# A change to a kernel

A Trainium2 kernel in Tile. Each change is traced through the code before it is run; then its result is given, and at the end why.

## The inputs

From the reference program:

~~~python
D_MODEL = 1024
BATCH = 1
SEQ = 256
DEPTH = 2
N_EVEN = (DEPTH + 1) // 2
N_ODD = DEPTH // 2
ALPHA = (2.0 * DEPTH) ** 0.25
BETA = (8.0 * DEPTH) ** -0.25
LN_EPS = 1e-5
POOL_WINDOWS = (2, 4, 8, 16)
POOL_GROUPS = len(POOL_WINDOWS)
POOL_CH = D_MODEL // 8
POOL_WIDTH = POOL_GROUPS * POOL_CH
HEAD_DIM = 64
N_Q_HEADS = D_MODEL // 128
N_KV_HEADS = 2
Q_GROUP = N_Q_HEADS // N_KV_HEADS
ATTN_WIDTH = N_Q_HEADS * HEAD_DIM
KV_WIDTH = N_KV_HEADS * HEAD_DIM
WINDOW = 128
BLOCK = 128
EVEN_IN = POOL_WIDTH + ATTN_WIDTH + 2 * KV_WIDTH
EVEN_MIX = POOL_WIDTH + ATTN_WIDTH
CHUNK = 128
SG_WIDTH = D_MODEL
SG_GROUPS = 8
SG_CH = SG_WIDTH // SG_GROUPS
D_FF = ((8 * D_MODEL // 3 + 127) // 128) * 128
N_EXPERTS = 8
TOP_K = 2
D_FF_EXPERT = 7 * D_MODEL // 2
kernel_name = "hybrid_pool_swa_gmlp_moe_deepnorm_adaln"
_first_inputs = setup_inputs
_narrow_inputs = setup_inputs
~~~

The reference program's inputs, by name, type and shape:

~~~text
x: float32 [1, 256, 1024]
c: float32 [1, 1024]
ada_w: float32 [2, 1024, 6144]
ada_b: float32 [2, 6144]
ln_g: float32 [2, 2, 1024]
ln_b: float32 [2, 2, 1024]
ev_w_in: float32 [1, 1024, 1280]
ev_pool_w: float32 [1, 4, 128, 128]
ev_pool_scale: float32 [1, 512]
ev_sink: float32 [1, 8]
ev_w_out: float32 [1, 1024, 1024]
od_w_in: float32 [1, 1024, 2048]
od_sg_ln_g: float32 [1, 1024]
od_sg_ln_b: float32 [1, 1024]
od_w_s: float32 [1, 8, 128, 128]
od_b_s: float32 [1, 8, 128]
od_w_out: float32 [1, 1024, 1024]
ffn_w_gate: float32 [1, 1024, 2816]
ffn_w_up: float32 [1, 1024, 2816]
ffn_w_down: float32 [1, 2816, 1024]
moe_w_router: float32 [1, 1024, 8]
moe_w_gate: float32 [1, 8, 1024, 3584]
moe_w_up: float32 [1, 8, 1024, 3584]
moe_w_down: float32 [1, 8, 3584, 1024]
~~~

## The kernel

This version passes the check below. Parts that the changes do not touch are left out, as marked.

~~~python
import math
import concourse.bass as bass
from concourse import masks, mybir
F32 = mybir.dt.float32
F32R = mybir.dt.float32r
I32 = mybir.dt.int32
AF = mybir.ActivationFunctionType
ALU = mybir.AluOpType
AX = mybir.AxisListType
P = 128
D = 1024
KD = D // P
S = 256
NT = S // P
ALPHA = (2.0 * 2) ** 0.25
EPS = 1e-5
DFF = 2816
NFB = DFF // P
FE = 3584
NFE = FE // 512
NE = 8
WINDOWS = (2, 4, 8, 16)
BIG = 1e33
def trunk(tc, x, c, ada_w, ada_b, ln_g, ln_b, ev_w_in, ev_pool_w, ev_pool_scale, ev_sink, ev_w_out,
          od_w_in, od_sg_ln_g, od_sg_ln_b, od_w_s, od_b_s, od_w_out, ffn_w_gate, ffn_w_up, ffn_w_down,
          moe_w_router, moe_w_gate, moe_w_up, moe_w_down, out):
    nc = tc.nc
    V, A, G, T = nc.vector, nc.scalar, nc.gpsimd, nc.tensor
    PSUM = bass.MemoryType.PSUM
    from contextlib import ExitStack
    es = ExitStack()
    ENG = mybir.EngineType
    es.enter_context(tc.manual_schedule(engines={ENG.SP}))
    in_order = es.enter_context(ExitStack())
    in_order.enter_context(tc.manual_schedule(engines={ENG.DVE, ENG.PE, ENG.Activation, ENG.Pool}))
    pool = lambda name, bufs, **kw: es.enter_context(tc.tile_pool(name=name, bufs=bufs, **kw))
    NW = 30
    ROOM = 5
    wp = pool("wp", NW)
    cst = pool("cst", 1)
    t4 = pool("t4", 2)
    sml = pool("sml", 2)
    w_in0 = ev_w_in[0]
    w_out0 = ev_w_out[0]
    def cols(w, c0, n, k0=0, nk=KD):
        return w[k0 * P:(k0 + nk) * P, c0:c0 + n].rearrange("(k p) n -> p k n", p=P)
    def rows(w, r0, nr=2):
        return w[r0:r0 + nr * P, :].rearrange("(k p) n -> p k n", p=P)
    def wtile(dt, name):
        return wp.tile([P, 1024], dt, tag="w", name=name)
    class Stream:
        AHEAD = 8
        AGE = 3
        def __init__(self):
            self.halves = []
            self.units = []
            self.made = 0
            self.ready = 0
            self.parts = {}
            self.raw = {}
            self.loaded = 0
            self.live = 0
            self.eager = False
            self.beats = 0
            self.todo = []
            self.gets = 0
            self.late = []
            self.ends = []
        def add(self, src, on_g=False, n=2):
            k = src.shape[1] // n
            self.units.append(range(len(self.halves), len(self.halves) + n))
            for i in range(n):
                self.halves.append((src[:, i * k:(i + 1) * k], on_g))
        def load(self):
            src, _ = self.halves[self.loaded]
            raw = wtile(F32, "raw").rearrange("p (k n) -> p k n", k=src.shape[1])
            nc.sync.dma_start(raw, src)
            self.raw[self.loaded] = raw
            self.loaded += 1
            self.live += 1
        def fill(self, room=ROOM):
            while self.live < NW - room and self.loaded < len(self.halves):
                self.load()
        def advance(self, n=1, lo=None):
            for _ in range(n):
                self.step(lo)
        def step(self, lo):
            if self.loaded == self.made:
                self.load()
            i = self.made
            self.made += 1
            raw = self.raw.pop(i)
            _, on_g = self.halves[i]
            if callable(on_g):
                on_g(raw)
                self.live -= 1
            else:
                self.ready += 1
                hi, lo_ = (wtile(F32R, n).rearrange("p (k n) -> p k n", k=raw.shape[1]) for n in ("hi", "lo"))
                A.activation(hi, raw, AF.Copy)
                (lo or (G if on_g else V)).tensor_tensor(lo_, raw, hi, op=ALU.subtract)
                self.parts[i] = hi, lo_
                self.live += 1
            if self.eager:
                self.fill()
        def prefetch(self):
            while self.ready < self.AHEAD and self.made < self.ends[0] and self.live < NW - 1:
                self.advance()
        def phase_end(self):
            self.ends.append(len(self.halves))
        def ensure(self, i):
            while self.made < i:
                self.advance()
            self.flush()
        def finish(self, n):
            for _ in range(n):
                self.late.pop(0)[1]()
        def flush(self, age=0):
            while self.late and self.late[0][0] + age <= self.gets:
                self.late.pop(0)[1]()
        def soon(self, n, fn):
            self.todo.append((self.beats + n, fn))
        def beat(self):
            self.beats += 1
            due = [fn for at, fn in self.todo if at <= self.beats]
            self.todo = [it for it in self.todo if it[0] > self.beats]
            for fn in due:
                fn()
        def get(self):
            unit = self.units[self.gets]
            self.gets += 1
            self.flush(self.AGE)
            for i in unit:
                while i not in self.parts:
                    self.advance()
                hi, lo = self.parts.pop(i)
                self.ready -= 1
                self.prefetch()
                for kk in range(hi.shape[1]):
                    yield hi[:, kk, :], lo[:, kk, :]
                self.live -= 2
                if self.eager:
                    self.fill()
                self.beat()
    st = Stream()
    mod = {}
    ada_end = {}
    def add_ada(l, j, spread=0, start=False, on_pe=()):
        part, c0 = divmod(j, 2)
        acc = {}
        def colsum(w, v):
            ps, i = acc["ps"], acc["n"]
            acc["n"] += 1
            for b in range(4):
                T.matmul(ps[:, i * 4 + b:i * 4 + b + 1], lhsT=w[:, b * P:(b + 1) * P], rhs=v, start=True, stop=True)
        def begin():
            if start:
                acc["ps"], acc["n"] = psum_a[0](), 0
            if len(st.late) > 2:
                st.late.pop(0)[1]()
            a = acc["a"] = accp[0].tile([P, 512], F32, tag="acc", name="acc", bufs=3)
            if part in (2, 5):
                for b in range(4):
                    r = l * 48 + j * 4 + b
                    G.tensor_scalar(a[:, b * P:(b + 1) * P], adab_rows, ident[:, r:r + 1], None, op0=ALU.mult)
        def work(h, raw):
# ... lines 167 to 169 left out
            for kk in range(2):
                k = h * 2 + kk
                w, v = raw[:, kk, :], cond[:, k:k + 1]
                if k in on_pe:
                    colsum(w, v)
                elif k >= KD - spread:
                    A.activation(w, w, AF.Copy, scale=v)
                    G.tensor_tensor(a, w, a, op=ALU.add)
                elif k == 0 and part not in (2, 5):
                    V.tensor_scalar(a, w, v, None, op0=ALU.mult)
                else:
                    V.scalar_tensor_tensor(a, w, v, a, op0=ALU.mult, op1=ALU.add)
            if h == 3:
                st.late.append((st.gets, finish))
        def finish():
            if part in (2, 5):
                ps = psum_a[0]()
                if c0 == 0:
                    mod[l, part] = t4.tile([P, D], F32, tag="gt", name="gt")
                T.matmul(ps, lhsT=ones, rhs=acc["a"], start=True, stop=True)
                A.activation(mod[l, part][:, c0 * 512:(c0 + 1) * 512], ps, AF.Copy, bias=1.0)
                return
            if c0 == 0:
                mod[l, part] = cst.tile([P, KD], F32, name=f"mod{l}{part}")
            if start:
                colsum(acc["a"], ones[:, 0:1])
                ps = sml.tile([P, 4], F32, tag="cols", name="cols")
                V.tensor_reduce(ps, acc["ps"][:, 0:4 * acc["n"]].rearrange("p (i b) -> p b i", b=4), op=ALU.add, axis=AX.X)
            else:
                ps = psum_a[0]()
                tr = accp[0].tile([P, 512], F32, tag="acct", name="acct", bufs=1)
                V.transpose(tr, acc["a"])
                quad = sml.tile([P, 4, 4], F32, tag="quad", name="quad")
                V.tensor_reduce(quad, tr.rearrange("p (m q b) -> p m q b", q=4, b=32), op=ALU.add, axis=AX.X)
                for q in range(4):
                    T.matmul(ps[q * 32:q * 32 + 32, 0:4], lhsT=fold32, rhs=quad[:, :, q], start=True, stop=True)
            bc = adab[:, l * 48 + j * 4:l * 48 + j * 4 + 4]
            V.scalar_tensor_tensor(mod[l, part][:, c0 * 4:c0 * 4 + 4], ps[:, 0:4], float(part in (1, 4)), bc,
                                   op0=ALU.add, op1=ALU.add)
        v = ada_w[l].rearrange("(p k) n -> p k n", k=KD)
        for h in range(4):
            st.halves.append((v[:, h * 2:h * 2 + 2, j * 512:(j + 1) * 512], lambda raw, h=h: work(h, raw)))
        ada_end[l, j] = len(st.halves)
    for q in range(2):
        add_ada(0, q, start=True, on_pe=() if q else (2, 5))
        add_ada(0, 2 + q, start=True, on_pe=() if q else (2, 5))
        w = [cols(w_in0, 1024, 256, q * 4, 4), cols(w_in0, 512, 512, q * 4, 4)]
        for i in (1, 0) if q == 0 else (0, 1):
            st.add(w[i], n=i + 1)
        st.add(cols(w_in0, 0, 512, q * 4, 4))
    st.add(rows(w_out0, 0))
    for j in (4, 5, 6, 7):
        add_ada(0, j, spread=4)
    for j in range(1, 4):
        st.add(rows(w_out0, j * 256))
    for j in (8, 9):
        add_ada(0, j, spread=2)
    st.phase_end()
    ADA = (0, 1, 1, 1, 2, 1, 1, 2, 1, 1, 1)
    rest = [(0, 10), (0, 11)] + [(1, j) for j in range(12)]
    for g in range(NFB // 2 + 1):
        if g < NFB // 2:
            st.add(cols(ffn_w_gate[0], g * 256, 256))
            st.add(cols(ffn_w_up[0], g * 256, 256))
            for _ in range(ADA[g]):
                add_ada(*rest.pop(0))
        if g:
            st.add(rows(ffn_w_down[0], g * 256 - 256), True)
    st.phase_end()
    for nh in range(2):
        for k0 in (0, 4):
            st.add(cols(od_w_in[0], D + nh * 512, 512, k0, 4))
    for j in range(4):
        st.add(cols(od_w_in[0], j * 256, 256))
        if rest:
            add_ada(*rest.pop(0))
    for j in range(4):
        st.add(rows(od_w_out[0], j * 256))
    assert not rest
    st.phase_end()
    def gu_units(e, f):
        for w in (moe_w_gate, moe_w_up):
            for k0 in (0, 4):
                st.add(cols(w[0, e], f * 512, 512, k0, 4))
    def d_units(e, f):
        for j in range(2):
            st.add(rows(moe_w_down[0, e], f * 512 + j * 256))
    steps = [(e, f) for e in range(NE) for f in range(NFE)]
    for i, (e, f) in enumerate(steps):
# ... lines 259 to 264 left out
    def mm3(ps, l, r, start, stop):
        T.matmul(ps, lhsT=l[0], rhs=r[0], start=start, stop=False)
        T.matmul(ps, lhsT=l[0], rhs=r[1], start=False, stop=False)
        last_mm[0] = T.matmul(ps, lhsT=l[1], rhs=r[0], start=False, stop=stop).ins
    ct = cst.tile([P, KD], F32, name="ct")
    A.dma_start(ct, c.rearrange("o (p k) -> p (o k)", k=KD))
    adab_rows = cst.tile([P, P], F32, name="adab_rows")
    V.memset(adab_rows, 0.0)
    A.dma_start(adab_rows[0:96, :], ada_b.rearrange("l (j p) -> (l j) p", p=P))
    cond = cst.tile([P, KD], F32, name="cond")
    A.activation(cond, ct, AF.Silu)
    ident = cst.tile([P, P], F32, name="ident")
    masks.make_identity(nc, ident)
    ones = cst.tile([P, P], F32, name="ones")
    V.memset(ones, 1.0)
    fold32 = cst.tile([P, 32], F32, name="fold32")
    V.tensor_reduce(fold32, ident.rearrange("p (q a) -> p a q", q=4), op=ALU.add, axis=AX.X)
    mhalf = cst.tile([P, 1], F32, name="mhalf")
    V.memset(mhalf, -0.5)
    NR = 32 + 32 + 4
    colt = cst.tile([P, NR], F32, name="colt")
    adab = cst.tile([P, 96], F32, name="adab")
    lncol = lambda i, l, j: colt[:, i * 32 + (l * 2 + j) * 8: i * 32 + (l * 2 + j) * 8 + 8]
    def bcast_row(row_ap, tag):
        bt = t4.tile([P, D], F32, tag=tag, name=tag, bufs=1)
        G.dma_start(bt, row_ap.to_broadcast([P, D]))
        return bt
    psum_a = [None]
    accp = [None]
    def fold(ml, part, l, j, name):
        st.ensure(ada_end[ml, part * 2 + 3])
        sh, sc = mod[ml, part], mod[ml, part + 1]
        sa = cst.tile([P, KD], F32, name=name + "sa")
        sb = cst.tile([P, KD], F32, name=name + "sb")
        G.tensor_tensor(sa, lncol(0, l, j), sc, op=ALU.mult)
        G.tensor_tensor(sb, lncol(1, l, j), sc, op=ALU.mult)
        G.tensor_tensor(sb, sb, sh, op=ALU.add)
        return sa, sb
    def layer_norm_stats(src, nch=2):
        s6 = sml.tile([P, nch, 6], F32, tag="s6", name="s6")
        for i in range(nch):
            V.bn_stats(s6[:, i, :], src[:, i * 512:(i + 1) * 512])
        mv = sml.tile([P, 2], F32, tag="mv", name="mv")
        V.bn_aggr(mv, s6)
        return rstd_of(mv)
    last_pow = [None]
    def rstd_of(mv):
        ve = sml.tile([P, 1], F32, tag="ve", name="ve")
        V.tensor_scalar(ve, mv[:, 1:2], EPS, None, op0=ALU.add)
        rs = sml.tile([P, 1], F32, tag="rs", name="rs")
        last_pow[0] = G.tensor_tensor(rs, ve, mhalf, op=ALU.pow).ins
        return mv[:, 0:1], rs
    def at_once(stages):
        for _ in stages:
            pass
    xt = [t4.tile([P, D], F32, tag="x", name=f"x{t}") for t in range(NT)]
    with ExitStack() as ph:
        ppool = lambda name, bufs, **kw: ph.enter_context(tc.tile_pool(name=name, bufs=bufs, **kw))
        t8 = ppool("t8", 4)
        accp[0] = ppool("accp", 1)
        hp = ppool("hp", 2)
        psy = ppool("psy", 4, space=PSUM)
        psa = ppool("psa", 4, space=PSUM)
        def hi_lo(dst_hi, dst_lo, src):
            a = A.activation(dst_hi, src, AF.Copy).ins
            return a, V.tensor_tensor(dst_lo, src, dst_hi, op=ALU.subtract).ins
        def sl2(pair, f):
            return tuple(f(p_) for p_ in pair)
        consts = t4.tile([P, 4, S], F32, tag="lng", name="consts", bufs=1)
        attn = t4.tile([P, 4, S], F32, tag="gt", name="attn")
# ... lines 335 to 337 left out
        for t in range(NT):
            n0, d0 = negd[t], dist[t]
            G.iota(n0, pattern=[[1, S]], base=-t * P, channel_multiplier=-1, allow_small_or_imprecise_dtypes=True)
            G.tensor_scalar(d0, n0, -1.0, None, op0=ALU.mult)
            V.tensor_tensor(d0, d0, n0, op=ALU.max)
            G.tensor_scalar(n0, d0, 128.0, -BIG, op0=ALU.is_gt, op1=ALU.mult)
            G.tensor_tensor(n0, n0, d0, op=ALU.subtract)
        bank = lambda: psa.tile([P, 512], F32, tag="a", name="bank")
        bank_y = lambda: psy.tile([P, 512], F32, tag="y", name="bank_y")
        sums = bank_y()
        ada_banks = (sums[:, i * 16:i * 16 + 16] for i in range(4))
        psum_a[0] = lambda: next(ada_banks)
        hh = t8.tile([P, KD, S], F32R, tag="t8", name="hh")
        hl = t8.tile([P, KD, S], F32R, tag="t8", name="hl")
        h = (hh, hl)
        def load_x(q):
            for t in range(NT):
                nc.sync.dma_start(xt[t][:, q * 512:q * 512 + 512], x[0, t * P:(t + 1) * P, q * 512:q * 512 + 512])
        def x_T(t, q):
            tp = bank().rearrange("p (k n) -> p k n", k=4)
            for k in range(4):
                T.transpose(tp[:, k, :], xt[t][:, (q * 4 + k) * P:(q * 4 + k + 1) * P], ident)
            return tp
        def modulate_x(src, q):
            hf = [hp.tile([P, 4, P], F32, tag="hf", name="hf") for _ in range(NT)]
            for k in range(4):
                kk = q * 4 + k
                sh, sc = mod[0, 0][:, kk:kk + 1], mod[0, 1][:, kk:kk + 1]
                A.activation(hf[0][:, k, :], src[0][:, k, :], AF.Identity, scale=sc, bias=sh)
                V.tensor_scalar(hf[1][:, k, :], src[1][:, k, :], sc, sh, op0=ALU.mult, op1=ALU.add)
            for t in range(NT):
                hi_lo(hh[:, q * 4:q * 4 + 4, t * P:(t + 1) * P], hl[:, q * 4:q * 4 + 4, t * P:(t + 1) * P], hf[t])
        psq = [bank_y().rearrange("p (j s) -> p j s", j=2) for i in range(2)]
        pskv = bank_y().rearrange("p (t n) -> p t n", t=2)
        psp = [bank() for t in range(NT)]
        def warm(n):
            for _ in range(n):
                T.matmul(sums[:, P:2 * P], lhsT=ones, rhs=ident, start=True, stop=True)
        def q_half(q):
            for k, w in enumerate(st.get()):
                kk = q * 4 + k
                for j in range(4):
                    mm3(psq[j // 2][:, j % 2, :], sl2(w, lambda a: a[:, j * P:(j + 1) * P]), sl2(h, lambda a: a[:, kk, :]),
                        kk == 0 and j % 2 == 0, kk == KD - 1 and j % 2 == 1)
        def kv_half(q):
            for k, w in enumerate(st.get()):
                kk = q * 4 + k
                for t in range(NT):
                    mm3(pskv[:, t, :], sl2(h, lambda a: a[:, kk, t * P:(t + 1) * P]), w, kk == 0 and t == 0, kk == KD - 1 and t == NT - 1)
        def pool_half(q):
            for k, w in enumerate(st.get()):
                kk = q * 4 + k
                for t in range(NT):
                    mm3(psp[t], sl2(h, lambda a: a[:, kk, t * P:(t + 1) * P]), w, kk == 0, kk == KD - 1)
                if k == 1:
                    yield
        sc = [None] * NT
        sms = [None] * NT
        def scores(t, banks):
            s_t = t8.tile([P, 2048], F32, tag="t8", name="scores").rearrange("p (h s) -> p h s", h=8)
            for j0 in (0, 2):
                ps = [banks[j0 // 2]().rearrange("p (j s) -> p j s", j=2) for b in range(2)]
                for j in range(2):
                    for b in range(2):
                        T.matmul(ps[b][:, j, :], lhsT=qT[j0 + j][b * 64:b * 64 + 64, t * P:(t + 1) * P],
                                 rhs=kT[b * 64:b * 64 + 64, j0 // 2, :], start=True, stop=True)
                for j in range(2):
                    for b in range(2):
                        hd = 2 * (j0 + j) + b
                        V.scalar_tensor_tensor(s_t[:, hd, :], negd[t], 2.0 ** -(hd + 1), ps[b][:, j, :],
                                               op0=ALU.mult, op1=ALU.add)
            sc[t] = s_t
        def softmax_max(t):
            m = sml.tile([P, 8], F32, tag="m", name="m")
            V.tensor_reduce(m, sc[t], op=ALU.max, axis=AX.X)
            V.tensor_tensor(m, m, sink, op=ALU.max)
            nm = sml.tile([P, 8], F32, tag="nm", name="nm")
            V.tensor_scalar(nm, m, -1.0, None, op0=ALU.mult)
            es_ = sml.tile([P, 8], F32, tag="es", name="es_")
            V.tensor_tensor(es_, sink, m, op=ALU.subtract)
            sms[t] = nm, es_
        def softmax_exp(t):
            nm, es_ = sms[t]
            sm = sml.tile([P, 8], F32, tag="sm", name="sm")
            A.activation(es_, es_, AF.Exp)
            for hd in range(8):
                A.activation(sc[t][:, hd, :], sc[t][:, hd, :], AF.Exp, bias=nm[:, hd:hd + 1],
                             accum_out=sm[:, hd:hd + 1])
            sms[t] = sm, es_
        def attend(t, copy):
            po = psa.tile([P, 8, 64], F32, tag="a", name="po")
            prT = [None] * 4
            def turned(j):
                tp = psa.tile([P, 2, 2, P], F32, tag="a", name="tpp")
                for b in range(2):
                    for s2 in range(2):
                        T.transpose(tp[:, b, s2, :], sc[t][:, 2 * j + b, s2 * P:(s2 + 1) * P], ident)
                prT[j] = t4.tile([P, 2, 2, P], F32, tag=("lng", "lnb")[j % 2], name="prT", bufs=1)
                copy(prT[j], tp)
            turned(0)
            for j in range(4):
                if j < 3:
                    turned(j + 1)
                for b in range(2):
                    for s2 in range(2):
                        T.matmul(po[:, 2 * j + b, :], lhsT=prT[j][:, b, s2, :], rhs=vt[:, s2, j // 2 * 64:j // 2 * 64 + 64],
                                 start=s2 == 0, stop=s2 == 1)
            sm, es_ = sms[t]
            V.tensor_tensor(sm, sm, es_, op=ALU.add)
            V.reciprocal(sm, sm)
            o = hp.tile([P, 8, 64], F32, tag="hf", name="o")
            V.tensor_tensor(o, po, sm.unsqueeze(2).to_broadcast([P, 8, 64]), op=ALU.mult)
            return o
        def attended(t, o):
            tp = psa.tile([P, 4, P], F32, tag="a", name="tpo")
            o = o.rearrange("p (k h) d -> p k (h d)", k=4)
            for k in range(4):
                T.transpose(tp[:, k, :], o[:, k, :], ident)
            sl = slice(4, 8), slice(t * P, (t + 1) * P)
            A.activation(yh[:, sl[0], sl[1]], tp, AF.Copy)
            V.tensor_tensor(yl[:, sl[0], sl[1]], tp, yh[:, sl[0], sl[1]], op=ALU.subtract)
        def out_proj(src):
            y = [[psy.tile([P, 512], F32, tag="y", name="y") for _ in range(2)] for _ in range(NT)]
            yield y
            def add(ks, ts=range(NT)):
                for t in ts:
                    for n in range(2):
                        for kk, w in ks:
                            mm3(y[t][n], sl2(src, lambda a: a[:, kk, t * P:(t + 1) * P]),
                                sl2(w, lambda a: a[:, n * 512:(n + 1) * 512]), kk == 0, kk == KD - 1)
            for u in range(2):
                for k, w in enumerate(st.get()):
                    add([(u * 2 + k, w)])
                    yield
            ws = list(zip(range(4, 8), list(st.get()) + list(st.get())))
            for t in range(NT):
                add(ws, (t,))
                if t == 0:
                    yield
        st.AHEAD, st.AGE = 0, 99
        tp = bank()
        T.transpose(tp[:, 0:96], adab_rows[0:96, :], ident[0:96, 0:96])
        V.tensor_copy(adab, tp[:, 0:96])
        st.advance(4)
        load_x(0)
        st.advance(1)
        st.flush()
        xT = [x_T(t, 0) for t in range(NT)]
        st.advance(3)
        st.advance(2, G)
        st.flush()
        modulate_x(xT, 0)
        st.advance(1, V)
        warm(4)
        q_half(0)
        st.advance(1, V)
        st.advance(1, G)
        kv_half(0)
        pool = pool_half(0)
        next(pool)
        rows_t = t4.tile([NR, P], F32, tag="lnb", name="rows_t", bufs=1)
        G.dma_start(rows_t[0:32, :], ln_g.rearrange("l j (k p) -> (l j k) p", p=P))
        G.dma_start(rows_t[32:64, :], ln_b.rearrange("l j (k p) -> (l j k) p", p=P))
        G.dma_start(rows_t[64:68, :], ev_pool_scale[0].rearrange("(k p) -> k p", p=P))
        sink = cst.tile([P, 8], F32, name="sink")
        G.dma_start(sink, ev_sink[0:1, :].to_broadcast([P, 8]))
        held = hp.tile([P, 8, P], F32, tag="r", name="held", bufs=1)
        wpool = held[:, 0:4, :]
        vt = held[:, 4:6, :]
        G.dma_start(wpool, ev_pool_w[0].rearrange("g c d -> c g d"))
        bs = cst.tile([8, P], F32, name="bs")
        G.dma_start(bs, od_b_s[0])
        wr = cst.tile([P, KD, NE], F32, name="wr")
        G.dma_start(wr, moe_w_router[0].rearrange("(k p) e -> p k e", p=P))
        band = [wtile(F32, "band").rearrange("p (g t n) -> p g t n", g=2, t=2) for _ in range(2)]
        for g, w in enumerate(WINDOWS):
            r = w // 2
# ... lines 515 to 519 left out
            for t in range(NT):
                G.tensor_scalar(band[g // 2][:, g % 2, t, :], dist[t], float(r), None, op0=ALU.is_le)
                G.tensor_tensor(band[g // 2][:, g % 2, t, :], band[g // 2][:, g % 2, t, :], cn, op=ALU.mult)
                G.tensor_tensor(band[g // 2][:, g % 2, t, t * P:(t + 1) * P], band[g // 2][:, g % 2, t, t * P:(t + 1) * P], ident,
                                op=ALU.subtract)
        next(pool, 0)
        st.advance(2)
        load_x(1)
        st.advance(2)
        st.eager = True
        xT = [x_T(t, 1) for t in range(NT)]
        st.advance(4)
        st.advance(1)
        st.flush()
        modulate_x(xT, 1)
        warm(12)
        st.advance(2)
        kv_half(1)
        kf = hp.tile([P, NT, 2, 2, 64], F32, tag="hf", name="kf")
        for t in range(NT):
            V.tensor_copy(kf[:, t], pskv[:, t, 0:P].rearrange("p (b d) -> p b d", b=2).unsqueeze(2).to_broadcast([P, 2, 2, 64]))
            A.activation(vt[:, t, :], pskv[:, t, P:2 * P], AF.Copy)
        q_half(1)
        st.advance(2)
        ps = bank()
        for t in range(NT):
            for b in range(2):
                T.transpose(ps[:, b * S + t * P:b * S + (t + 1) * P], kf[:, t, b].rearrange("p j d -> p (j d)"), ident)
        qall = t4.tile([P, 4, S], F32, tag="z", name="qall")
        qT = [qall[:, j, :] for j in range(4)]
        for i in range(2):
            A.activation(qall[:, 2 * i:2 * i + 2, :], psq[i], AF.Copy, scale=0.125)
        V.tensor_copy(kT, ps.rearrange("p (b s) -> p b s", b=2))
        ps = bank()
        T.transpose(ps[:, 0:NR], rows_t, ident[0:NR, 0:NR])
        V.tensor_copy(colt, ps[:, 0:NR])
        pool = pool_half(1)
        next(pool)
        st.advance(6)
        scores(0, (bank, bank_y))
        next(pool, 0)
        pt = t4.tile([P, NT, 512], F32, tag="z", name="pt")
        for t in range(NT):
            A.activation(pt[:, t, :], psp[t], AF.Copy)
        softmax_max(0)
        softmax_exp(0)
        scores(1, (bank_y, bank_y))
        psum_a[0] = bank
        softmax_max(1)
        st.advance(2)
        yh = t8.tile([P, KD, S], F32R, tag="t8", name="yh")
        yl = t8.tile([P, KD, S], F32R, tag="t8", name="yl")
        psg = []
        def pooled(g):
            ps = psa.tile([P, 512], F32, tag="a", name="psg")
            for t in range(NT):
                T.matmul(ps[:, 0:S], lhsT=pt[:, t, g * P:(g + 1) * P], rhs=band[g // 2][:, g % 2, t, :],
                         start=t == 0, stop=t == NT - 1)
            pd = hp.tile([P, S], F32, tag="hf", name="pd")
            A.activation(pd, ps[:, 0:S], AF.Copy)
            psg.append((ps, pd))
        def mixed(g):
            ps, pd = psg[g]
            T.matmul(ps[:, S:2 * S], lhsT=wpool[:, g, :], rhs=pd, start=True, stop=True)
            scale = colt[:, 64 + g:65 + g]
            A.activation(yh[:, g, :], ps[:, S:2 * S], AF.Copy, scale=scale)
            V.scalar_tensor_tensor(yl[:, g, :], ps[:, S:2 * S], scale, yh[:, g, :], op0=ALU.mult, op1=ALU.subtract)
        pooled(0)
        for g in range(4):
            if g < 3:
                pooled(g + 1)
            mixed(g)
        st.advance(2)
        softmax_exp(1)
        proj = out_proj((yh, yl))
        y = next(proj)
        o = [attend(0, V.tensor_copy)]
        st.advance(4)
        next(proj)
        attended(0, o[0])
        st.finish(2)
        next(proj)
        st.advance(2)
        o.append(attend(1, A.copy))
        st.advance(4)
        next(proj)
        attended(1, o[1])
        next(proj)
        st.advance(4)
        next(proj)
        st.finish(2)
        st.advance(8)
        at_once(proj)
        earlier = cst.tile([P, NE, NE], F32, name="earlier")
        G.iota(earlier, pattern=[[1, NE], [-1, NE]], base=0, channel_multiplier=0, allow_small_or_imprecise_dtypes=True)
        G.tensor_scalar(earlier, earlier, 0.0, None, op0=ALU.is_gt)
        upto = cst.tile([P, P], F32, name="upto")
        G.iota(upto, pattern=[[1, P]], base=0, channel_multiplier=-1, allow_small_or_imprecise_dtypes=True)
        G.tensor_scalar(upto, upto, 0.0, None, op0=ALU.is_ge)
        slot = cst.tile([P, P], F32, name="slot")
        G.iota(slot, pattern=[[1, P]], base=0, channel_multiplier=0, allow_small_or_imprecise_dtypes=True)
        def keep_warm(n):
            ps = psa.tile([P, 512], F32, tag="a", name="idle")
            for _ in range(n):
                T.matmul(ps[:, 0:P], lhsT=ones, rhs=ident, start=True, stop=True)
        def norm_modulate(y, gt, sa, sb, keep=None):
            if keep is None:
                hh, hl = (t8.tile([P, KD, S], F32R, tag="t8", name=n) for n in ("hh", "hl"))
            z = [t4.tile([P, D], F32, tag="z", name="z", bufs=2) for _ in range(NT)]
            def stats(t):
                s6 = sml.tile([P, 2, 6], F32, tag="s6", name="s6")
                for h in range(2):
                    sl = slice(h * 512, h * 512 + 512)
                    V.tensor_tensor(z[t][:, sl], y[t][h], gt[:, sl], op=ALU.mult)
                    V.scalar_tensor_tensor(z[t][:, sl], xt[t][:, sl], ALPHA, z[t][:, sl], op0=ALU.mult, op1=ALU.add)
                    V.bn_stats(s6[:, h, :], z[t][:, sl])
                mv = sml.tile([P, 2], F32, tag="mv", name="mv")
                V.bn_aggr(mv, s6)
                return rstd_of(mv)
            def transposed(t, q):
                tp = psa.tile([P, 4, P], F32, tag="a", name="tp")
                for k in range(4):
                    T.transpose(tp[:, k, :], z[t][:, (q * 4 + k) * P:(q * 4 + k + 1) * P], ident)
                return tp
            def affine(tp, t, q, eng):
                sl = slice(q * 4, q * 4 + 4), slice(t * P, (t + 1) * P)
                hf = keep[:, sl[0], sl[1]] if keep is not None else hp.tile([P, 4, P], F32, tag="hf", name="hf")
                for k in range(4):
                    kk = q * 4 + k
                    if eng is V:
                        V.tensor_scalar(hf[:, k, :], tp[:, k, :], sa[:, kk:kk + 1], sb[:, kk:kk + 1],
                                        op0=ALU.mult, op1=ALU.add)
                    else:
                        A.activation(hf[:, k, :], tp[:, k, :], AF.Identity, scale=sa[:, kk:kk + 1], bias=sb[:, kk:kk + 1])
                if keep is None:
                    A.activation(hh[:, sl[0], sl[1]], hf, AF.Copy)
                    return lambda: V.tensor_tensor(hl[:, sl[0], sl[1]], hf, hh[:, sl[0], sl[1]], op=ALU.subtract)
                return lambda: None
            mu, rs = stats(0)
            nb = sml.tile([P, 1], F32, tag="nb", name="nb")
            G.tensor_scalar(nb, mu, -1.0, rs, op0=ALU.mult, op1=ALU.mult)
            for h in range(2):
                sl = slice(h * 512, h * 512 + 512)
                A.activation(z[0][:, sl], z[0][:, sl], AF.Identity, scale=rs, bias=nb)
            tps = [transposed(0, q) for q in range(2)]
            lows = [affine(tp, 0, q, A) for q, tp in enumerate(tps)]
            mu, rs = stats(1)
            for h in range(2):
                sl = slice(h * 512, h * 512 + 512)
                V.tensor_scalar(z[1][:, sl], z[1][:, sl], mu, rs, op0=ALU.subtract, op1=ALU.mult)
            for fn in lows:
                fn()
            if keep is None:
                st.ends.pop(0)
                st.advance(1, G)
            keep_warm(12)
            tps = [transposed(1, q) for q in range(2)]
            lows = [affine(tp, 1, q, (A, V)[q]) for q, tp in enumerate(tps)]
            for fn in lows:
                fn()
            if keep is None:
                st.prefetch()
                keep_warm(4)
                return z, (hh, hl)
            return z, None
        def next_x(z, l, j):
            gr = bcast_row(ln_g[l, j:j + 1, :], "lng")
            br = bcast_row(ln_b[l, j:j + 1, :], "lnb")
            for t in range(NT):
                xt[t] = t4.tile([P, D], F32, tag="x", name="x")
                G.tensor_tensor(xt[t], z[t], gr, op=ALU.mult)
                G.tensor_tensor(xt[t], xt[t], br, op=ALU.add)
        del st.AHEAD, st.AGE
        sa, sb = fold(0, 3, 0, 0, "f0")
        z, h = norm_modulate(y, mod[0, 2], sa, sb)
        next_x(z, 0, 0)
        y = [[psy.tile([P, 512], F32, tag="y", name="y") for _ in range(2)] for _ in range(NT)]
        acts = [t8.tile([P, 2, 2, S], F32R, tag="t8", name="acts") for _ in range(2)]
        NG = NFB // 2
        def ffn_gu(g):
            pss = [psa.tile([P, 2, S], F32, tag="a", name="psgu") for _ in range(2)]
            sg = [hp.tile([P, S], F32, tag="hf", name="sg") for _ in range(2)]
            for i in range(2):
                for k, w in enumerate(st.get()):
                    for b in range(2):
# ... lines 705 to 712 left out
        def ffn_down(g):
            act = [(acts[g % 2][:, b, 0, :], acts[g % 2][:, b, 1, :]) for b in range(2)]
            if g < NG - 1:
                for b, w in enumerate(st.get()):
                    for t in range(NT):
                        for n in range(2):
                            mm3(y[t][n], sl2(act[b], lambda a: a[:, t * P:(t + 1) * P]),
                                sl2(w, lambda a: a[:, n * 512:(n + 1) * 512]), g == 0 and b == 0, False)
                return
            ws = list(st.get())
# ... lines 723 to 735 left out
        sgg = bcast_row(od_sg_ln_g[0:1, :], "lng")
        sgb = bcast_row(od_sg_ln_b[0:1, :], "lnb")
        wst = hp.tile([P, 8, P], F32, tag="r", name="wst", bufs=1)
        G.dma_start(wst, od_w_s[0].rearrange("g t s -> t g s"))
        wsT = wst
        vn = [t4.tile([P, D], F32, tag="z", name="vn") for _ in range(NT)]
        s6s = [sml.tile([P, 2, 6], F32, tag="s6", name="s6") for _ in range(NT)]
        for n in range(2):
            ps2 = [psa.tile([P, 512], F32, tag="a", name="psv") for _ in range(NT)]
# ... lines 745 to 752 left out
        for q in range(2):
            tp = psa.tile([P, 4, P], F32, tag="a", name="tpw")
# ... lines 755 to 757 left out
        for t in range(NT):
            mv = sml.tile([P, 2], F32, tag="mv", name="mv")
            V.bn_aggr(mv, s6s[t])
            mu, rs = rstd_of(mv)
            V.tensor_scalar(vn[t], vn[t], mu, rs, op0=ALU.subtract, op1=ALU.mult)
            V.tensor_tensor(vn[t], vn[t], sgg, op=ALU.mult)
            G.tensor_tensor(vn[t], vn[t], sgb, op=ALU.add)
        uT = t8.tile([P, KD, S], F32, tag="t8", name="uT")
        for u in range(4):
            ps = [psa.tile([P, 512], F32, tag="a", name="psu") for _ in range(2)]
# ... lines 768 to 773 left out
        ph_ = t8.tile([P, KD, S], F32R, tag="t8", name="ph_")
        pl_ = t8.tile([P, KD, S], F32R, tag="t8", name="pl_")
        for g in range(8):
            ps = psa.tile([P, NT, P], F32, tag="a", name="pssv")
            T.matmul(ps, lhsT=ident[0:8, g:g + 1].to_broadcast([8, P]), rhs=bs.unsqueeze(1).to_broadcast([8, NT, P]),
                     start=True, stop=False)
            for t in range(NT):
                T.matmul(ps[:, t, :], lhsT=vn[t][:, g * P:(g + 1) * P], rhs=wsT[:, g, :], start=False, stop=t == NT - 1)
            pf = hp.tile([P, S], F32, tag="hf", name="pf")
            V.tensor_tensor(pf, uT[:, g, :], ps.rearrange("p t n -> p (t n)"), op=ALU.mult)
            hi_lo(ph_[:, g, :], pl_[:, g, :], pf)
        proj = out_proj((ph_, pl_))
        y = next(proj)
        at_once(proj)
        sa, sb = fold(1, 3, 1, 0, "f1")
        hT = t8.tile([P, KD, S], F32, tag="t8", name="hT")
        z, _ = norm_modulate(y, mod[1, 2], sa, sb, hT)
        next_x(z, 1, 0)
        for t in range(NT):
            A.activation(xt[t], xt[t], AF.Copy, scale=ALPHA)
        st.flush()
        gt = mod[1, 5]
        lng = bcast_row(ln_g[1, 1:2, :], "lng")
        lnb = bcast_row(ln_b[1, 1:2, :], "lnb")
        ps = psa.tile([P, 512], F32, tag="a", name="pslg")
        for t in range(NT):
# ... lines 800 to 802 left out
        lg = cst.tile([P, NT, NE], F32, name="lg")
        V.tensor_copy(lg, ps[:, 0:NT * NE].rearrange("p (t e) -> p t e", t=NT))
        mask = cst.tile([P, NT, NE], F32, name="mask")
        gate = cst.tile([P, NT, NE], F32, name="gate")
        rank = cst.tile([P, NT, NE], F32, name="rank")
        for t in range(NT):
            oth = lg[:, t:t + 1, :].to_broadcast([P, NE, NE])
            own = lg[:, t, :].unsqueeze(2).to_broadcast([P, NE, NE])
            gtr = sml.tile([P, NE, NE], F32, tag="gtr", name="gtr")
            eq = sml.tile([P, NE, NE], F32, tag="eq", name="eq")
# ... lines 813 to 817 left out
        V.tensor_scalar(mask, rank, 2.0, None, op0=ALU.is_lt)
        ps = psa.tile([P, 512], F32, tag="a", name="pspos")
        T.matmul(ps[:, 0:NE], lhsT=upto, rhs=mask[:, 0, :], start=True, stop=True)
        T.matmul(ps[:, NE:2 * NE], lhsT=ones, rhs=mask[:, 0, :], start=True, stop=False)
        T.matmul(ps[:, NE:2 * NE], lhsT=upto, rhs=mask[:, 1, :], start=False, stop=True)
        T.matmul(ps[:, 2 * NE:3 * NE], lhsT=ones, rhs=mask[:, 0, :], start=True, stop=False)
        T.matmul(ps[:, 2 * NE:3 * NE], lhsT=ones, rhs=mask[:, 1, :], start=False, stop=True)
        posm = cst.tile([P, NT, NE], F32, name="posm")
        V.tensor_tensor(posm, mask, ps[:, 0:NT * NE].rearrange("p (t e) -> p t e", t=NT), op=ALU.mult)
        V.tensor_scalar(posm, posm, -1.0, None, op0=ALU.add)
        cmax = cst.tile([1, 1], F32, name="cmax")
        V.tensor_reduce(cmax, ps[0:1, 2 * NE:3 * NE], op=ALU.max, axis=AX.X)
        cint = cst.tile([1, 1], I32, name="cint")
        V.tensor_copy(cint, cmax)
    with ExitStack() as ph:
        ppool = lambda name, bufs, **kw: ph.enter_context(tc.tile_pool(name=name, bufs=bufs, **kw))
        m4 = ppool("m4", 1)
        m2 = ppool("m2", 2)
        m1 = ppool("m1", 1)
        psa = ppool("psa2", 4, space=PSUM)
        psy = ppool("psy2", 2, space=PSUM)
        pst = ppool("pst2", 2, space=PSUM)
        yacc = xt
        selected = [None]
        def select(e, base):
            oh = m1.tile([P, NT, P], F32, tag="oh", name="oh", bufs=2)
            for t in range(NT):
                selected[0] = V.tensor_scalar(oh[:, t, :], slot, float(base), posm[:, t, e:e + 1],
                                              op0=ALU.add, op1=ALU.is_equal).ins
            return oh
        def gather(oh, q):
            ps = pst.tile([P, 4, P], F32, tag="t", name="psg")
            for k in range(4):
                kk = q * 4 + k
                for t in range(NT):
                    T.matmul(ps[:, k, :], lhsT=z[t][:, kk * P:(kk + 1) * P], rhs=oh[:, t, :],
                             start=t == 0, stop=t == NT - 1)
            return ps
        def affine(dst, ps, q):
            for k in range(4):
                kk = q * 4 + k
                A.activation(dst[:, k, :], ps[:, k, :], AF.Identity, scale=sa[:, kk:kk + 1], bias=sb[:, kk:kk + 1])
        def expert_in(e, res):
            oh = select(e, 0)
            hh = m4.tile([P, KD, P], F32R, tag="hh", name="hh", bufs=2)
            hl = m4.tile([P, KD, P], F32R, tag="hl", name="hl", bufs=2)
            ohT = m1.tile([P, S], F32R, tag="ohT", name="ohT", bufs=2)
            res[:] = (hh, hl), ohT
            for q in range(2):
# ... lines 867 to 870 left out
                hf = m2.tile([P, 4, P], F32, tag="hf", name="hf")
                affine(hf, ps, q)
                yield
                A.activation(hh[:, sl, :], hf, AF.Copy)
                V.tensor_tensor(hl[:, sl, :], hf, hh[:, sl, :], op=ALU.subtract)
            yield
            ps = pst.tile([P, 512], F32, tag="t", name="pso")
            for t in range(NT):
                T.transpose(ps[:, t * P:(t + 1) * P], oh[:, t, :], ident)
            yield
            A.activation(ohT, ps[:, 0:S], AF.Copy)
        def by_halves(stages):
            if next(stages, stages) is not stages:
                st.soon(1, lambda: by_halves(stages))
        def up_gate(which, h, ps):
            for u in range(2):
                for k, w in enumerate(st.get()):
                    kk = u * 4 + k
                    mm3(ps, sl2(h, lambda a: a[:, kk, :]), w, kk == 0, kk == KD - 1)
        def act_T(act, res):
            ps = pst.tile([P, 4, P], F32, tag="t", name="psT")
            for k in range(4):
                T.transpose(ps[:, k, :], act[:, k * P:(k + 1) * P], ident)
            ah = m2.tile([P, 4, P], F32R, tag="ah", name="ah")
            al = m2.tile([P, 4, P], F32R, tag="al", name="al")
            res[:] = ah, al
            yield
            A.activation(ah, ps, AF.Copy)
            V.tensor_tensor(al, ps, ah, op=ALU.subtract)
        def down(f, aT, y):
            for u in range(2):
                for k, w in enumerate(st.get()):
                    kk = u * 2 + k
                    for n in range(2):
                        mm3(y[n], sl2(aT, lambda a: a[:, kk, :]), sl2(w, lambda a: a[:, n * 512:(n + 1) * 512]),
                            f == 0 and kk == 0, f == NFE - 1 and kk == 3)
        def expert_out(y, res):
            yh = m4.tile([P, D], F32R, tag="yh", name="yh")
            yl = m4.tile([P, D], F32R, tag="yl", name="yl")
            res[:] = yh, yl
            for n in range(2):
                sl = slice(n * 512, n * 512 + 512)
                yf = m1.tile([P, 512], F32, tag="yf", name="yf")
                V.tensor_tensor(yf, y[n], gt[:, sl], op=ALU.mult)
                A.activation(yh[:, sl], yf, AF.Copy)
                yield
                V.tensor_tensor(yl[:, sl], yf, yh[:, sl], op=ALU.subtract)
        def scatter(e, ohT, ys):
            for t in range(NT):
                for n in range(2):
                    sl = slice(n * 512, n * 512 + 512)
                    ps = pst.tile([P, 512], F32, tag="t", name="pssc")
                    for i, yy in enumerate(ys):
                        T.matmul(ps, lhsT=ohT[:, t * P:(t + 1) * P], rhs=yy[:, sl], start=i == 0,
                                 stop=i == len(ys) - 1)
                    yield
                    V.scalar_tensor_tensor(yacc[t][:, sl], ps, gate[:, t, e:e + 1], yacc[t][:, sl],
                                           op0=ALU.mult, op1=ALU.add)
        def load_raw(src, k):
            raw = []
            for half in range(2):
                w = wtile(F32, "raw").rearrange("p (k n) -> p k n", k=k // 2)
                nc.sync.dma_start(w, src[:, half * k // 2:(half + 1) * k // 2])
                raw += [w[:, i, :] for i in range(k // 2)]
            return raw
        def overflow(e):
            oh = select(e, P)
            h2 = m4.tile([P, KD, P], F32, tag="hh", name="h2", bufs=2)
            for q in range(2):
                affine(h2[:, q * 4:q * 4 + 4, :], gather(oh, q), q)
            y = [psy.tile([P, 512], F32, tag="y", name="y2") for _ in range(2)]
            for f in range(NFE):
                gu = []
                for w in (moe_w_gate, moe_w_up):
                    ps = psa.tile([P, 512], F32, tag="a", name="ps2")
# ... lines 946 to 950 left out
                act = m2.tile([P, 512], F32, tag="ah", name="act2")
                A.activation(act, gu[0], AF.Silu)
                V.tensor_tensor(act, act, gu[1], op=ALU.mult)
                ps = pst.tile([P, 4, P], F32, tag="t", name="psT2")
                for k in range(4):
                    T.transpose(ps[:, k, :], act[:, k * P:(k + 1) * P], ident)
                aT = m2.tile([P, 4, P], F32, tag="al", name="aT2")
# ... lines 958 to 965 left out
            yf = m4.tile([P, D], F32, tag="hl", name="yf2", bufs=2)
# ... lines 967 to 969 left out
            ps = pst.tile([P, 512], F32, tag="t", name="pso2")
            for t in range(NT):
                T.transpose(ps[:, t * P:(t + 1) * P], oh[:, t, :], ident)
            ohT = m1.tile([P, S], F32, tag="oh", name="ohT2", bufs=2)
# ... lines 974 to 979 left out
        mx = sml.tile([P, NT], F32, tag="mx", name="mx")
        V.tensor_reduce(mx, lg, op=ALU.max, axis=AX.X)
        V.tensor_tensor(gate, lg, mx.unsqueeze(2).to_broadcast([P, NT, NE]), op=ALU.subtract)
        A.activation(gate, gate, AF.Exp)
        V.tensor_tensor(gate, gate, mask, op=ALU.mult)
        sm = sml.tile([P, NT], F32, tag="sme", name="sme")
        V.tensor_reduce(sm, gate, op=ALU.add, axis=AX.X)
        V.reciprocal(sm, sm)
        V.tensor_tensor(gate, gate, sm.unsqueeze(2).to_broadcast([P, NT, NE]), op=ALU.mult)
        cnt = nc.values_load(cint[:, :], min_val=0, max_val=S)
        prev = None
        for e, f in steps:
# ... lines 992 to 997 left out
            pg = psa.tile([P, 512], F32, tag="a", name="pg")
            pu = psa.tile([P, 512], F32, tag="a", name="pu")
            up_gate(0, h, pg)
            act = m2.tile([P, 512], F32, tag="act", name="act")
# ... lines 1002 to 1006 left out
            if prev is not None:
                pe, pf, paT, pohT = prev
                if pf == 0:
                    y = [psy.tile([P, 512], F32, tag="y", name="y") for _ in range(2)]
# ... lines 1011 to 1026 left out
        for t in range(NT):
            mu, rs = layer_norm_stats(yacc[t])
            o = m4.tile([P, D], F32, tag="hh", name="o", bufs=2)
# ... lines 1030 to 1033 left out
_INS = ["x", "c", "ada_w", "ada_b", "ln_g", "ln_b", "ev_w_in", "ev_pool_w", "ev_pool_scale", "ev_sink", "ev_w_out",
        "od_w_in", "od_sg_ln_g", "od_sg_ln_b", "od_w_s", "od_b_s", "od_w_out", "ffn_w_gate", "ffn_w_up", "ffn_w_down",
        "moe_w_router", "moe_w_gate", "moe_w_up", "moe_w_down"]
def kernel(**inputs):
# ... lines 1038 to 1043 left out
    for name in _INS:
        a = np.ascontiguousarray(inputs[name])
        arrays[f"in_{name}"] = a
        args.append(nc.dram_tensor(f"in_{name}", a.shape, mybir.dt.from_np(a.dtype), kind="ExternalInput").ap())
    args.append(nc.dram_tensor("out", (1, S, D), F32, kind="ExternalOutput").ap())
# ... lines 1049 to 1053 left out
~~~

## The check

Each version is built for the chip and then run in the instruction-level simulator with its race detector on. The run must end, and the outputs must be finite and agree with the reference within bounds. A version can fail by a data race, a semaphore race, a deadlock, NaN or inf, wrong values, a read of memory that it has not written, or a refusal by the build. The simulator fills memory that was never written with NaN and refuses most reads of bytes that still belong to an earlier tile. Tile gives a tile its slot at its first write; tiles of one tag take their slots in the order in which the code first writes them, while other ready work may be reordered; a deadlock over slots is found when the kernel is built.

## Change 1, to the kernel above

~~~diff
--- before.py
+++ after.py
@@ -218,12 +218,15 @@
             st.add(w[i], n=i + 1)
         st.add(cols(w_in0, 0, 512, q * 4, 4))
     st.add(rows(w_out0, 0))
-    for j in (4, 5, 6, 7):
+    for j in (4, 5):
         add_ada(0, j, spread=4)
-    for j in range(1, 4):
+    st.add(rows(w_out0, 256))
+    for j in (6, 7):
+        add_ada(0, j, spread=4)
+    for j in (2, 3):
         st.add(rows(w_out0, j * 256))
     for j in (8, 9):
-        add_ada(0, j, spread=2)
+        add_ada(0, j, spread=4)
     st.phase_end()
     ADA = (0, 1, 1, 1, 2, 1, 1, 2, 1, 1, 1)
     rest = [(0, 10), (0, 11)] + [(1, j) for j in range(12)]
@@ -555,41 +558,34 @@
         V.tensor_copy(colt, ps[:, 0:NR])
         pool = pool_half(1)
         next(pool)
-        st.advance(6)
+        st.advance(2)
+        st.advance(4)
         scores(0, (bank, bank_y))
         next(pool, 0)
         pt = t4.tile([P, NT, 512], F32, tag="z", name="pt")
         for t in range(NT):
             A.activation(pt[:, t, :], psp[t], AF.Copy)
         softmax_max(0)
+        psum_a[0] = bank
+        yh = t8.tile([P, KD, S], F32R, tag="t8", name="yh")
+        yl = t8.tile([P, KD, S], F32R, tag="t8", name="yl")
+        pd = t4.tile([P, 4, S], F32, tag="lnb", name="pd", bufs=1)
+        psg = []
+        for g in range(4):
+            psg.append(bank())
+            for t in range(NT):
+                T.matmul(psg[g][:, 0:S], lhsT=pt[:, t, g * P:(g + 1) * P], rhs=band[g // 2][:, g % 2, t, :],
+                         start=t == 0, stop=t == NT - 1)
+            A.activation(pd[:, g, :], psg[g][:, 0:S], AF.Copy)
         softmax_exp(0)
         scores(1, (bank_y, bank_y))
-        psum_a[0] = bank
         softmax_max(1)
-        st.advance(2)
-        yh = t8.tile([P, KD, S], F32R, tag="t8", name="yh")
-        yl = t8.tile([P, KD, S], F32R, tag="t8", name="yl")
-        psg = []
-        def pooled(g):
-            ps = psa.tile([P, 512], F32, tag="a", name="psg")
-            for t in range(NT):
-                T.matmul(ps[:, 0:S], lhsT=pt[:, t, g * P:(g + 1) * P], rhs=band[g // 2][:, g % 2, t, :],
-                         start=t == 0, stop=t == NT - 1)
-            pd = hp.tile([P, S], F32, tag="hf", name="pd")
-            A.activation(pd, ps[:, 0:S], AF.Copy)
-            psg.append((ps, pd))
-        def mixed(g):
-            ps, pd = psg[g]
-            T.matmul(ps[:, S:2 * S], lhsT=wpool[:, g, :], rhs=pd, start=True, stop=True)
+        for g in range(4):
+            ps = psg[g][:, S:2 * S]
+            T.matmul(ps, lhsT=wpool[:, g, :], rhs=pd[:, g, :], start=True, stop=True)
             scale = colt[:, 64 + g:65 + g]
-            A.activation(yh[:, g, :], ps[:, S:2 * S], AF.Copy, scale=scale)
-            V.scalar_tensor_tensor(yl[:, g, :], ps[:, S:2 * S], scale, yh[:, g, :], op0=ALU.mult, op1=ALU.subtract)
-        pooled(0)
-        for g in range(4):
-            if g < 3:
-                pooled(g + 1)
-            mixed(g)
-        st.advance(2)
+            A.activation(yh[:, g, :], ps, AF.Copy, scale=scale)
+            V.scalar_tensor_tensor(yl[:, g, :], ps, scale, yh[:, g, :], op0=ALU.mult, op1=ALU.subtract)
         softmax_exp(1)
         proj = out_proj((yh, yl))
         y = next(proj)
@@ -597,15 +593,17 @@
         st.advance(4)
         next(proj)
         attended(0, o[0])
+        st.advance(2)
+        next(proj)
         st.finish(2)
-        next(proj)
         st.advance(2)
         o.append(attend(1, A.copy))
         st.advance(4)
         next(proj)
         attended(1, o[1])
+        st.advance(2)
         next(proj)
-        st.advance(4)
+        st.advance(2)
         next(proj)
         st.finish(2)
         st.advance(8)
~~~

### Trace

1. Hunks in order.
 - Stream list: `rows(w_out0, 256)` moves between ada j=4,5 and j=6,7, and ada j=8,9 get `spread=4`. This touches half indices 28 to 57 and the "w" tag.
 - `st.advance(6)` becomes 2 + 4.
 - `psum_a[0] = bank` moves up.
 - Pooling: four `psg` banks (psa, tag "a") are held at once. `pd` moves from hp "hf" to t4 "lnb" as [P, 4, S]. The band matmuls move ahead of `softmax_exp(0)`, the wpool matmuls stay after `softmax_max(1)`, and two `st.advance(2)` go.
 - Out projection: advances of 2 are placed before the third `next(proj)` and before the fifth. `finish(2)` follows the third. The `advance(4)` before the sixth becomes 2.

2. Half numbering. Each q of the first loop gives 4 + 4 (ada), 2 + 1 (q, kv) and 2 (pool) = 13, so 26 in all. Then rows0 is 26-27, ada4 28-31, ada5 32-35, rows1 36-37, ada6 38-41, ada7 42-45, rows2 46-47, rows3 48-49, ada8 50-53 and ada9 54-57. `made` reaches 26 before `pool_half(1)` and 32 after 2 + 4, exactly as with 6.

3. Does the moved `psum_a[0] = bank` come in time? The four ada banks go to the `start` sums of j=0..3. The next consumer is `finish` of j=4, reached only through `st.finish(2)`, since `flush(99)` pops nothing and `begin` pops only with `len(st.late) > 2`. That is after the assignment. Closed.

4. PSUM tag "a", four slots. `psp` holds two and scores(0) takes two. The `pt` copies free the first pair, and the V reads in `scores(0)` free the second. Then four `psg` take all four. `scores(1, (bank_y, bank_y))` uses psy only, so no one asks for "a" until `attend(0)` creates `po`, after the `mixed` reads. No advance in between calls a bank. Closed. Within one bank, `start=True` on columns S:2S comes after columns 0:S have been finished and read by the `pd` copy; the PSUM page says clearing bits leaves data alone. Closed.

5. `pd` in tag "lnb", bufs=1: the earlier holder is `rows_t`, last read by `T.transpose(ps[:, 0:NR], rows_t, ...)`, before. The next is `prT[1]`, written in `attend` after the four wpool matmuls have been issued on PE. `pd` has writer A and reader PE, all four slices written. Its 4 KiB per partition equals `bcast_row`'s tile in the same tag. Closed.

6. t8 has four slots: hh, hl, sc0, sc1, yh, yl. The tile() call for yh now precedes scores(1), but the first write of yh is in the later loop, after sc1's first write, so the order is unchanged. hh and hl are freed by pool_half(1). Closed.

7. `spread=4` for j=8,9 (part 4): k=0 goes through the overwriting V op, and k in 4..7 through A scaling and G add onto `a`. All are SBUF operands. Closed. Accumulators: acc4 and acc5 are finished by `finish(2)` before ada6 begins, so three "acc" slots suffice.

8. Does each unit arrive at its get in order? Units follow add order: rows0, rows1, rows2, rows3. `attend(0)`, then `advance(4)`: made 36. Second next: rows0 k=0. `advance(2)`: 38 (rows1). Third next; finish(2) pops j=4,5. `advance(2)`: 40, `advance(4)`: 44. Fourth next: rows1 k=0, available. `advance(2)`: 46. Fifth next. `advance(2)`: 48, only rows2. The sixth next evaluates `ws = list(zip(range(4, 8), list(st.get()) + list(st.get())))`, so halves 48 and 49 are made inside the second `list(st.get())`. In the version before, `advance(4)` had made 50 there beforehand. Question: does tag "w" have slots for them?

9. Live counts. Eager begins with live 0; the first eager step fills to 25 (`live < NW - room`, 30 - 5). At made 21 live is 25. kv +1, q +2: 28. Get kv: 26. Get q: 24, fill 25; 23, fill 25. Pool halves: 27. `next(pool)` stops inside half 24. rows0: 29. ada4, four steps: 25. Pool end: 23, fill 25, twice. The real holding at rows0 with the two `band` tiles was 31 counted, less the two of half 24 whose reads were already issued: 29, with a transient of 30 while the last lo is written. It fits exactly.

10. Onward. ada5: each step 24, fill 25. rows0 half 26 suspended; rows1: 27. Third next: 25, no fill. ada6 and ada7 up to made 44: 25. Fourth next: half 27 is dropped, 23, fill 25. 44 and 45: 25. Fifth next: half 36 is dropped, 23, fill 25. rows2: 27. Sixth next: half 37 is dropped, 25. The bands are long read.

11. The first `list(st.get())`: half 46 yields, then `self.live -= 2` gives 23 and fill loads two raws. Half 47: again 23, two loads, 25. The list drains the generator before any matmul on these tiles is emitted. So the counted 25 are all raws (48 to 72), and four further tiles (hi, lo of 46 and 47) are held for matmuls still to come: 29 of 30 slots.

12. The second `list(st.get())` calls `advance()` for half 48. `A.activation(hi, raw, AF.Copy)` takes slot 30. `tensor_tensor(lo_, raw, hi, ...)` then needs a 31st. What could free one?
 - raw 48: its last reader is this very lo write.
 - raws 49 to 72: read by later steps, after lo 48 in first-write order and on V, which is scheduled in order.
 - hi 48: read by matmuls of kk=6.
 - rows2 hi/lo: last read by `add(ws, (1,))`. PE gets there only after `add(ws, (0,))`, which includes kk=6 and needs lo 48.

 Every holder waits on lo 48, and lo 48 waits on a holder. The cycle is closed.

13. Does the earlier code meet the same overbooking? There, halves 46 to 49 were split before the lists began. Draining also left 25 counted plus 8 held, but the tiles over 30 were raw loads on SP, waiting for matmuls that needed no new "w" slot. So it drains; the distinction is where hi/lo 48 are first written.

14. Could the fill's loads be written after lo 48 instead? They are emitted earlier in code, SP is under `manual_schedule`, and tiles of one tag are first written in code order, so the raws take slots first. The omitted lines in `work` do not change `live`'s visible updates in `step`; were one more slot held, it would only be tighter.

15. Weighing: values, banks and the other tags close. The slot cycle in "w" at the sixth `next(proj)` is certain on every schedule and is met when the build allocates slots, before any simulation. The forecast is a deadlock found at build.

Verdict before the run: it deadlocks (chance of passing: 5 in 100).

### Result

The version deadlocked.

~~~text
DeadlockException: Deadlock detected!
Tile lo_1110 (needed by I-1112, InstTensorTensor from kernel.py::101) is waiting for a slot of tag 'w' of pool 'wp' (bufs=30); all of that tag's slots are held by hi_1093, hi_1097, hi_1109, lo_1094, lo_1098, raw_1025, raw_1031, raw_1036, raw_1040, raw_1042, raw_1044, raw_1069, raw_1075, raw_1077, raw_1079, raw_1101, raw_1103, raw_1105, raw_1107, raw_650, raw_730, raw_732, raw_746, raw_748, raw_899, raw_903, raw_909, raw_915, raw_966, raw_970.
If the tiles on a line above must be live at the same time, raise bufs= for their tag or give some of them another tag.
  line 1047, in kernel: with tile.TileContext(nc) as tc:
~~~

## Trying a fix

Steps 11 and 12 found it. `lo_1110` is the low part of half 48 and `hi_1109` its high part; `hi_1093`, `lo_1094`, `hi_1097` and `lo_1098` belong to halves 46 and 47; the 25 raws complete the 30 slots of tag 'w'. Halves 48 and 49 must be split before the lists drain.

~~~diff
--- before.py
+++ after.py
@@ -604,5 +604,5 @@
         st.advance(2)
         next(proj)
-        st.advance(2)
+        st.advance(4)
         next(proj)
         st.finish(2)
~~~

With `made` at 50 before the sixth `next(proj)`, the lists split nothing. The added splits raise `live` from 27 to 29, and the write of the last lo holds 30 tiles, exactly `NW`. Later only raw loads exceed the slots, and they wait for matmuls that need no new "w" tile; raws 50 to 57 for `st.advance(8)` are already placed. The risks are the exact fit and a fault in values or races hidden by the deadlock; both look small. Chance of passing: 88 in 100.

The patched version passed the check.

The build now finds slots for every tile and the check passes, which bears out that the fault lay in splitting halves 48 and 49 inside the lists; the patched version was not run on a chip. The run shows no tile count, so the peak of 30 rests on the count alone. The patch cures the fault. It gives up the late split of those halves and restores the 24 steps of the earlier code. `fill` still counts drained tiles as free, and reserving more room there is another place to mend.

## Why change 1 failed

The deciding rule is stated with the check: a tile takes its slot at its first write, and tiles of one tag are first written in code order. Before the change, 24 steps instead of 22 lay between `next(pool)` of `pool_half(1)` and the sixth `next(proj)`. Halves 46 to 49 were therefore split before the lists, and only raw loads had to wait.

On a chip. The build stops while the instructions are being ordered, so no program exists and nothing reaches a chip.

The trace in hindsight. The forecast was right, and steps 11 and 12 decided it.

Step 12 is false in one detail: raws 49 to 72 are "read by later steps, after lo 48 in first-write order and on V". With `spread=4` the raws of halves 52, 53, 56 and 57 are read by A and G, and so are those of half 58, which is split by `st.advance(1, G)`, and of halves 70 and 71, the first `ffn_w_down` rows, which are added with `on_g` true; the other halves that are split are read by A as well as V. They stay held all the same: A must first write hi 49, which also lacks a slot.

Step 1 also puts the first touched half too low: halves 28 to 35 are as before, and the first that differs is 36. The numbering in step 2 is right, so nothing rests on this.

The result settles the doubt of step 14: the four late raws did take slots ahead of lo 48. Neither `work` nor another left-out line decided the case. The patched version bears this out, since it changes only the number of steps before the sixth `next(proj)`.

To carry over. When a change moves prefetch steps relative to a generator drained by `list(...)`, count the slots at every tile created inside the drain (here hi 48 still fits and lo 48 does not): tiles whose counter is already released are still held by matmuls not yet issued, and the refill may have used their places.
